# A change to a kernel

A Trainium2 kernel in raw Bass. Each change is traced through the code before it is run; then its result is given, and at the end why.

## The inputs

From the reference program:

~~~python
D_MODEL = 1024
BATCH = 1
SEQ = 512
DEPTH = 1
DEC_BATCH = 1
DEC_SEQ = 64
PAST_LEN = 1024
CHUNK = 64
D_MIX = D_MODEL
D_POOL = D_MIX // 2
POOL_WINDOWS = (2, 4, 8, 16)
N_POOL_GROUPS = len(POOL_WINDOWS)
POOL_GROUP_W = D_POOL // N_POOL_GROUPS
POOL_HIST = max(POOL_WINDOWS) - 1
D_FOX = D_MIX - D_POOL
FOX_HEADS = 8
FOX_HEAD_DIM = D_FOX // FOX_HEADS
Q_BLOCK = 128
N_MEM = 256
MEM_HEADS = 4
MEM_HEAD_DIM = D_MODEL // MEM_HEADS
D_FF = ((8 * D_MODEL // 3 + 127) // 128) * 128
CONV_W = 3
D_IN = D_POOL + 3 * D_FOX + FOX_HEADS
FORGET_BIAS = 3.0
EPS = 1e-6
kernel_name = 'hybrid_pool_fox_stream_encoder_step'
_drawn_inputs = setup_inputs
def setup_inputs(seed: int = 0) -> dict:
    key = jax.random.key(seed)
    ks = jax.random.split(key, 32)
    f32 = jnp.float32
    nrm = lambda k, shape, s: jax.random.normal(k, shape, f32) * s
    inp = {
        'x_prompt': nrm(ks[0], (BATCH, SEQ, D_MODEL), 1.0),
        'x_sample': nrm(ks[1], (DEC_BATCH, DEC_SEQ, D_MODEL), 1.0),
        'cache_fox_k': nrm(ks[2], (DEPTH, DEC_BATCH, PAST_LEN, FOX_HEADS, FOX_HEAD_DIM), 1.0),
        'cache_fox_v': nrm(ks[3], (DEPTH, DEC_BATCH, PAST_LEN, FOX_HEADS, FOX_HEAD_DIM), 1.0),
        'cache_fox_logf': jax.nn.log_sigmoid(FORGET_BIAS + nrm(ks[4], (DEPTH, DEC_BATCH, PAST_LEN, FOX_HEADS), 1.0)),
        'state_pool': nrm(ks[5], (DEPTH, DEC_BATCH, POOL_HIST, D_POOL), 1.0),
        'state_ffn_conv': nrm(ks[6], (DEPTH, DEC_BATCH, CONV_W - 1, D_FF), 1.0),
        'cache_mem_k': nrm(ks[7], (DEPTH, DEC_BATCH, N_MEM, MEM_HEADS, MEM_HEAD_DIM), 1.0),
        'cache_mem_v': nrm(ks[8], (DEPTH, DEC_BATCH, N_MEM, MEM_HEADS, MEM_HEAD_DIM), 1.0),
        'mem_prompt': nrm(ks[9], (BATCH, N_MEM, D_MODEL), 1.0),
        'g_mix': 1.0 + nrm(ks[10], (DEPTH, D_MODEL), 0.05),
        'w_in': nrm(ks[11], (DEPTH, D_MODEL, D_IN), D_MODEL ** -0.5),
        'b_f': FORGET_BIAS + nrm(ks[12], (DEPTH, FOX_HEADS), 0.5),
        'w_pool': nrm(ks[13], (DEPTH, N_POOL_GROUPS, POOL_GROUP_W, POOL_GROUP_W), POOL_GROUP_W ** -0.5),
        'pool_scale': 1.0 + nrm(ks[14], (DEPTH, D_POOL), 0.1),
        'w_o': nrm(ks[15], (DEPTH, D_MIX, D_MODEL), D_MIX ** -0.5),
        'g_xq': 1.0 + nrm(ks[16], (DEPTH, D_MODEL), 0.05),
        'g_mkv': 1.0 + nrm(ks[17], (DEPTH, D_MODEL), 0.05),
        'w_mq': nrm(ks[18], (DEPTH, D_MODEL, D_MODEL), D_MODEL ** -0.5),
        'w_mk': nrm(ks[19], (DEPTH, D_MODEL, D_MODEL), D_MODEL ** -0.5),
        'w_mv': nrm(ks[20], (DEPTH, D_MODEL, D_MODEL), D_MODEL ** -0.5),
        'w_mo': nrm(ks[21], (DEPTH, D_MODEL, D_MODEL), D_MODEL ** -0.5),
        'g_ffn': 1.0 + nrm(ks[22], (DEPTH, D_MODEL), 0.05),
        'w_up': nrm(ks[23], (DEPTH, D_MODEL, 2 * D_FF), D_MODEL ** -0.5),
        'conv_w': nrm(ks[24], (DEPTH, CONV_W, D_FF), CONV_W ** -0.5),
        'conv_b': nrm(ks[25], (DEPTH, D_FF), 0.01),
        'w_down': nrm(ks[26], (DEPTH, D_FF, D_MODEL), D_FF ** -0.5),
        'g_final': 1.0 + nrm(ks[27], (D_MODEL,), 0.05),
    }
    return inp
def setup_inputs(seed=0):
    import zlib
    import numpy as np
    out = dict(_drawn_inputs(seed))
    spreads = {}
    factors = {'cache_fox_logf': 3.535, 'g_xq': 8.0, 'conv_b': 8.0}
    for name, (base, spread) in spreads.items():
        noise = np.random.default_rng([zlib.crc32(name.encode()), seed]).standard_normal(out[name].shape)
        drawn = base * np.exp(spread * noise) if base else spread * noise
        out[name] = __import__('jax').numpy.asarray(drawn.astype(out[name].dtype))
    for name, factor in factors.items():
        out[name] = (out[name] * factor).astype(out[name].dtype)
    return out
~~~

## The kernel

This version passes the check below. Parts that the changes do not touch are left out, as marked.

~~~python
from contextlib import ExitStack
import concourse.bass as bass
from concourse import mybir
from concourse.alu_op_type import AluOpType as ALU
ACT = mybir.ActivationFunctionType
F32 = mybir.dt.float32
F32R = mybir.dt.float32r
X = mybir.AxisListType.X
P = 128
EPS = 1e-6
MASKED = -1e30
DMA_SCRATCH = 3072
class Tally:
    def __init__(self, sem):
        self.sem, self.now = sem, 0
# ... lines 16 to 18 left out
def build(nc, a, o):
    TP, D = a["x_prompt"].shape[1:]
    TS = a["x_sample"].shape[1]
    T = TP + TS
    H = T // 2
    KT = D // P
    PAST, HEADS, DH = a["cache_fox_k"].shape[2:]
    DFOX = HEADS * DH
    PAIRS = HEADS // 2
# ... lines 28 to 33 left out
    NT = TP // P
    CT = PAST // P
    KEYS = PAST + TS
# ... lines 37 to 42 left out
    W_V, W_QK, W_U, W_O, W_MK, W_MV, W_MQ, W_MO = 0, 4, 12, 16, 24, 32, 40, 48
    A_QK, A_U, A_O, A_MQ, A_MO = 0, 8, 16, 24, 32
    W_UP, W_DOWN, A_UP, A_DOWN = [], [], [], []
    w_all, a_all = 56, 40
    for _, nf in CHUNKS:
# ... lines 48 to 70 left out
    def fill_units(s):
        return range(UNIT_AT[s], UNIT_AT[s + 1]) if s < len(UNITS) else ()
# ... lines 73 to 77 left out
    decay_s_dram = nc.dram_tensor("decay_sample", (HEADS, KEYS), F32, kind="Internal").ap()
    ctx = ExitStack()
    with ctx:
# ... lines 81 to 94 left out
        w_hi = [place(f"w_hi{s}", [P, D], F32R) for s in range(2)]
        w_lo = [place(f"w_lo{s}", [P, D], F32R) for s in range(2)]
        flat_a = [place(f"a_{s}", [P, KT * T + P - TS], F32R) for s in ("hi", "lo")]
        a_hi, a_lo = (x[:, 0:KT * T].rearrange("p (k t) -> p k t", k=KT) for x in flat_a)
# ... lines 99 to 117 left out
        stat = place("stat", [P, 64])
# ... lines 119 to 132 left out
        own_both = place("own_both", [TS, HEADS, 2, DH], F32R)
# ... lines 134 to 136 left out
        k_hi = place("k_hi", [P, 2, T], F32R)
        k_lo = place("k_lo", [P, 2, T], F32R)
        k_new = place("k_new", [P, PAIRS, T])
# ... lines 140 to 161 left out
        log_s = place("log_s", [HEADS, KEYS])
        ones_row = place("ones_row", [HEADS, KEYS])
        cum_p = place("cum_p", [HEADS, TP])
        cum_s = place("cum_s", [HEADS, KEYS])
# ... lines 166 to 177 left out
        vs_sum = place("vs_sum", [TS, DFOX])
# ... lines 179 to 255 left out
        ps = [ctx.enter_context(nc.psum_tensor(f"ps{n}", [P, 2, 512], F32)) for n in range(4)]
        ACC, SC, OB = ps[0:2], ps[2], ps[3]
        TB = [ps[1][:, 0], ps[1][:, 1]]
        def sem(name):
            return ctx.enter_context(nc.semaphore(name))
        weight_landed = [sem("weight_landed0"), sem("weight_landed1")]
        weight_hi_ready, weight_lo_ready, weight_used = sem("weight_hi_ready"), sem("weight_lo_ready"), sem("weight_used")
        acc_free = sem("acc_free")
        half_done, half_hi_ready, half_free = sem("half_done"), sem("half_hi_ready"), sem("half_free")
# ... lines 265 to 279 left out
        weight_high_used = sem("weight_high_used")
        hs_hi_ready = sem("hs_hi_ready")
        vs_ready, vs_low, gate_low = sem("vs_ready"), sem("vs_low"), sem("gate_low")
        v_copied, v_free = sem("v_copied"), sem("v_free")
# ... lines 284 to 297 stand in the diff
        pv_done, o_hi_ready, o_free = sem("pv_done"), sem("o_hi_ready"), sem("o_free")
        vc_hi_ready, vc_ready = sem("vc_hi_ready"), sem("vc_ready")
        misc_landed, mem_landed = sem("misc_landed"), sem("mem_landed")
        wp_landed, wp_hi_ready, wp_ready = sem("wp_landed"), sem("wp_hi_ready"), sem("wp_ready")
# ... lines 302 to 329 left out
        def halves(acc):
            return acc[:, :, 0:H]
        def by_half(x):
            return x.rearrange("p (h t) -> p h t", h=2)
# ... lines 334 to 337 left out
        def project(slot, x_hi, x_lo, acc, feature_tiles, total, ready=None, late=1, first=0, last=None):
            last = total - 1 if last is None else last
            for k in feature_tiles:
# ... lines 341 to 343 left out
                for w, x in ((w_hi, x_hi), (w_hi, x_lo), (w_lo, x_hi)):
                    for h in range(2):
                        mm = nc.tensor.matmul(acc[:, h, 0:H], w[slot][:, c], x[:, k, h * H:h * H + H],
                                              start=(k == first and w is w_hi and x is x_hi),
                                              stop=(k == last and w is w_lo))
            if feature_tiles[-1] == last:
                mm.then_inc(weight_used, 1)
# ... lines 351 to 356 left out
        def round_weights(eng, n, slot, late=False):
            fewer = 16 * MEMORY_EARLY if late or (isinstance(n, int) and n >= W_MQ) else 0
            eng.wait_ge(weight_landed[slot], (n // 2) * 16 + 16 - fewer if isinstance(n, int) else n * 8 + (16 - 8 * slot - fewer))
            if not isinstance(n, int) or n >= 2:
                eng.wait_ge(weight_used, n - 1)
            nc.scalar.activation(w_hi[slot][:], w_raw[slot][:], ACT.Copy).then_inc(weight_hi_ready, 1)
        def rest_of_weights(eng, n, slot):
            eng.wait_ge(weight_hi_ready, n + 1)
            nc.vector.tensor_tensor(w_lo[slot][:], w_raw[slot][:], w_hi[slot][:].bitcast(F32),
                                    ALU.subtract).then_inc(weight_lo_ready, 1)
        def minus(out, x, hi):
            return nc.vector.tensor_tensor(out, x, hi, ALU.subtract)
        def scaled_minus(out, x, scale, hi):
            return nc.vector.scalar_tensor_tensor(out, x, scale, hi, ALU.mult, ALU.subtract)
        def f32(x):
            return x.bitcast(F32)
# ... lines 373 to 415 left out
        def half_task(i):
            n, half = W_QK + 2 + i // 2, i % 2
            return n, half, (n - W_QK) // 2, (n - W_QK) % 2
# ... lines 419 to 424 left out
        def hi_slots(x):
            return x[..., 1, :]
        def lo_slots(x):
            return x[..., 0, :]
        def by_head(x):
            return x.rearrange("p (h d) -> p h d", d=DH)
# ... lines 431 to 445 left out
        U_ORDER = [3, 2, 1, 0]
# ... lines 447 to 511 left out
        def _(sp):
# ... lines 513 to 526 left out
            def load(n, slot, source, shape=None):
                if not isinstance(n, int) or n >= 2:
                    sp.wait_ge(weight_lo_ready, n - 1)
# ... lines 530 to 555 left out
            for i in range(2 * KT):
                w = (a["w_mk"][0] if i < KT else a["w_mv"][0])[i % KT * P:i % KT * P + P, :]
                if i == 4:
                    sp.wait_ge(weight_used, W_O + KT)
                elif i != 5:
                    sp.wait_ge(weight_lo_ready, W_MK + i - (1 if i < 4 else 3))
                raw, landed, _ = memory_raw(i)
# ... lines 563 to 576 left out
        def _(pool):
# ... lines 578 to 584 left out
            nc.gpsimd.memset(stat[:], 1.0).then_inc(early_ready, 1)
# ... lines 586 to 606 left out
            nc.gpsimd.affine_select(out=causal[:], in_=causal[:], compare_op=ALU.is_ge, fill=MASKED, base=0,
                                    pattern=[[-1, P]], channel_multiplier=1).then_inc(masks_ready, 1)
            for t in range(16):
                nc.gpsimd.memset(early_count[:, t:t + 1], 1.0 / (t + 1))
            pool.wait_ge(cols_turned, 2)
            nc.gpsimd.memset(u_all[:, :, 0:NHIST], 0.0).then_inc(masks_ready, 1)
# ... lines 613 to 622 stand in the diff
                if j >= 1:
                    pool.wait_ge(scores_taken, ENTRIES * (j - 1) + NT * (h + 1))
                row = decay_p_dram[2 * j + h:2 * j + h + 1, :]
                pool.dma_start(decay_p[:, h, ROW:ROW + NT, :].rearrange("p c q -> p (c q)"),
                               row.partition_broadcast(P)).then_inc(decay_landed[h], 16)
            def expand_decay(j, h):
                pool.wait_ge(decay_landed[h], 16 * (j + 1))
                runs = decay_p[:, h]
                for t in (1, 2):
                    nc.gpsimd.tensor_copy(runs[:, RUN[t]:RUN[t] + t, :], runs[:, ROW:ROW + t, :])
                nc.gpsimd.tensor_tensor(runs[:, 0:ROW:NT - 1, :], runs[:, ROW:ROW + NT - 1, :],
                                        causal[:].unsqueeze(1).to_broadcast([P, NT - 1, P]), ALU.add)
                last = runs[:, ROW + NT - 1, :]
                nc.gpsimd.tensor_tensor(last, last, causal[:], ALU.add).then_inc(decay_ready[h], 1)
            def weights_low(n):
                pool.wait_ge(weight_hi_ready, n + 1)
                pool.wait_ge(weight_lo_ready, n)
# ... lines 640 to 642 left out
                ins.then_inc(weight_lo_ready, 1)
# ... lines 644 to 662 left out
            def load_sample(j):
                if j >= 1:
                    pool.wait_ge(scores_taken, ENTRIES * j)
                for h in range(2):
                    row = decay_s_dram[2 * j + h:2 * j + h + 1, :]
                    pool.dma_start(decay_s[h * DH:h * DH + DH, :], row.partition_broadcast(DH)).then_inc(decay_s_landed, 16)
# ... lines 669 to 675 left out
                if j >= 1:
                    pool.wait_ge(vc_ready, j)
                pool.dma_start(vc_raw[:], a["cache_fox_v"][0, 0, :, heads, :].rearrange("(c p) h d -> p c (h d)", p=P)).then_inc(cache_v_landed, 16)
# ... lines 679 to 688 stand in the diff
                    weights_low(W_QK + 2 * j + 3)
                    mask_sample(j)
                if j + 1 < PAIRS:
# ... lines 692 to 696 left out
                if j + 1 < PAIRS:
                    load_cache_v(j + 1)
                    weights_low(W_QK + 2 * j + 4)
                    expand_decay(j + 1, 0)
# ... lines 701 to 704 left out
            pool.wait_ge(acc_free, A_U + 1)
            window(nc.gpsimd, U_ORDER[0], after, sums_of(0)).then_inc(window_ready, 1)
            pool.wait_ge(turn_done, TURN[("P", N_ENTRIES - 4)] + 1)
            pool.wait_ge(acc_free, A_U + 2)
# ... lines 709 to 711 left out
            pool.wait_ge(weight_used, W_O)
# ... lines 713 to 721 left out
            pool.wait_ge(weight_used, W_O + KT)
# ... lines 723 to 732 left out
            pool.wait_ge(acc_free, A_UP[0])
# ... lines 734 to 738 left out
        def _(act):
# ... lines 740 to 743 left out
            def copy(out, x, scale=1.0):
                return nc.scalar.activation(out, x, ACT.Copy, scale=scale)
            act.wait_ge(early_ready, 2)
            nc.scalar.activation(stat[:, 60:61], stat[:, 61:62], ACT.Sqrt)
            def squares_of(t):
# ... lines 749 to 752 left out
                nc.scalar.activation(square[0:r, :], x_tok[0:r, t, :], ACT.Square,
                                     accum_out=stat[0:r, t:t + 1]).then_inc(x_squared, 1)
            def turned_hi(k):
                act.wait_ge(h_turned, k + 1)
                copy(a_hi[:, k, 0:TP], turn_bank(k), g_mix[:, k:k + 1]).then_inc(h_hi_ready, 1)
# ... lines 758 to 760 left out
            def normed_high(k):
                act.wait_ge(weight_used, k // 2 + 1)
                act.wait_ge(normed_made, k + 1)
                copy(a_hi[:, k, :], normed[:, k % 2, :]).then_inc(normed_hi, 1)
# ... lines 765 to 770 left out
            copy(w_hi[0][:, 0:DFOX], w_raw[0][:, 0:DFOX]).then_inc(weight_first_hi, 1)
            turned_hi(1)
            act.wait_ge(weight_landed[0], 16)
            copy(w_hi[0][:, DFOX:2 * DFOX], w_raw[0][:, DFOX:2 * DFOX]).then_inc(weight_hi_ready, 1)
# ... lines 775 to 811 left out
            for t in range(NT):
                bank, scale = ACC[t // 2][:, t % 2], stat[:, 48 + t:49 + t]
                copy(hi_slots(v_both[:, t]), by_head(bank), scale)
                copy(v_out[:, t, :], bank, scale).then_inc(v_copied, 1)
# ... lines 816 to 822 left out
            scale = stat[0:TS, 48 + NT:49 + NT]
            copy(hi_slots(own_both[:]), by_head(vs_sum[:]), scale)
            copy(v_out[0:TS, NT, :], vs_sum[:], scale).then_inc(v_copied, 1)
            def finish_q(j):
                n, b, acc = W_QK + 2 * j, j % 2, ACC[0]
                act.wait_ge(weight_used, n + 1)
                if j >= 2:
                    act.wait_ge(scores_done, ENTRIES * (j - 1))
                copy(by_half(q_hi[0:DH, b, 0:T]), halves(acc[0:DH]), QSCALE)
                for d, x in second_head(q_hi[DH:P, b], acc[DH:P]):
                    ins = copy(d, x, QSCALE)
                ins.then_inc(qk_hi_ready, 1)
# ... lines 835 to 842 stand in the diff
                    return
                b, acc = j % 2, ACC[0]
                if half == 0:
                    act.wait_ge(half_done, i // 2 + 1)
                else:
                    act.wait_ge(weight_used, n + 1)
                if keys:
                    c = slice(half * H, half * H + H)
                    copy(k_hi[:, b, c], acc[:, half, 0:H])
                    ins = copy(k_new[:, j, c], acc[:, half, 0:H])
                else:
                    if j >= 2:
                        act.wait_ge(scores_done, ENTRIES * (j - 1))
                    for d, x in query_pieces(q_hi[:, b], acc, half):
                        ins = copy(d, x, QSCALE)
                ins.then_inc(half_hi_ready, 1)
            round_weights(act, 6, 0)
# ... lines 860 to 865 stand in the diff
                    act.wait_ge(scores_taken, s + 1)
                    p = prob_p[:, prompt_slot(s), 0:keys_of(e)]
                    nc.scalar.activation(p, p, ACT.Exp, bias=fox_stat[:, s, 0:1], scale=-1.0,
                                         accum_out=fox_stat[:, s, 1:2]).then_inc(exp_done, 1)
                elif e == ENTRIES - 1:
# ... lines 871 to 873 left out
            for s in range(STEPS):
# ... lines 875 to 877 left out
                if e == 6 and j < PAIRS:
# ... lines 879 to 881 left out
                    copy(hi_slots(vc_both[:]), vc_raw[:].rearrange("p c (h d) -> p (c h) d", h=2)).then_inc(vc_hi_ready, 1)
# ... lines 883 to 917 left out
            def pool_result(n):
                g = U_ORDER[n]
                act.wait_ge(pool_done, n + 1)
                copy(by_half(b_hi[:, g, :]), halves(pool_bank(n)), pool_scale[:, g:g + 1]).then_inc(pool_hi_ready, 1)
# ... lines 922 to 962 left out
            def root(n, bank):
                act.wait_ge(mean_done, n)
                nc.scalar.activation(by_half(inv_rms[:]), bank[:, :, 0:H], ACT.Sqrt, bias=eps[:]).then_inc(root_done, 1)
            residual_steps(W_O, 0, 1)
            def memory_weights(i):
                raw, landed, count = memory_raw(i)
                act.wait_ge(landed, count)
                act.wait_ge(weight_lo_ready, W_MK + i - 1)
                act.wait_ge(weight_high_used, i - 1)
                copy(w_hi[i % 2][:], raw[:]).then_inc(weight_hi_ready, 1)
# ... lines 973 to 984 left out
            act.wait_ge(weight_used, W_MK + KT)
# ... lines 986 to 998 left out
            act.wait_ge(weight_used, W_MV + KT)
            for t in range(MT):
                copy(mv_hi[:, 0, t, :].rearrange("p (b c) -> p b c", b=2), ACC[t][:], stat[:, 20 + t:21 + t]).then_inc(kv_hi, 1)
            act.wait_ge(stored, 16 * 9)
            act.wait_ge(mk_turned, 4)
            for t in range(MT):
                act.wait_ge(kv_lo, t + 1)
                kept(t, ACC[t]).then_inc(kv_out, 1)
            def queries(k):
                act.wait_ge(acc_free, A_MQ + 1 + k)
# ... lines 1009 to 1021 left out
            def turned_hi(m):
# ... lines 1023 to 1025 left out
                else:
                    copy(mpt_hi[:], ACC[1][:]).then_inc(mt_hi, 1)
# ... lines 1028 to 1082 left out
            for t in range(NT + 1):
                r = P if t < NT else TS
                act.wait_ge(y_turned, t + 1)
                nc.scalar.activation(y_junk[0:r, :].rearrange("p (b c) -> p b c", b=2), final_bank(t)[0:r], ACT.Square,
                                     accum_out=stat[0:r, 40 + t:41 + t]).then_inc(y_squared, 1)
# ... lines 1088 to 1091 left out
        def _(dve):
            link = Tally(dve_link)
            add, mult, sub = ALU.add, ALU.mult, ALU.subtract
# ... lines 1095 to 1098 left out
            def turned_lo(k):
                dve.wait_ge(h_hi_ready, k + 1)
                scaled_minus(a_lo[:, k, 0:TP], turn_bank(k), g_mix[:, k:k + 1], f32(a_hi[:, k, 0:TP])).then_inc(h_lo_ready, 1)
            def normed_value(k):
                if k >= 2:
                    dve.wait_ge(normed_ready, k - 1)
                nc.vector.scalar_tensor_tensor(normed[:, k % 2, :], x_keep[:, k, :], g_mix[:, k:k + 1], inv_rms[:], mult,
                                               mult).then_inc(normed_made, 1)
            def normed_low(k):
                dve.wait_ge(normed_hi, k + 1)
                minus(a_lo[:, k, :], normed[:, k % 2, :], f32(a_hi[:, k, :])).then_inc(normed_ready, 1)
# ... lines 1110 to 1114 left out
            minus(w_lo[0][:, 0:DFOX], w_raw[0][:, 0:DFOX], f32(w_hi[0][:, 0:DFOX])).then_inc(weight_first_lo, 1)
            turned_lo(1)
            dve.wait_ge(hs_turned, 1)
            nc.vector.tensor_tensor(x_gained_s[:], SC[:, 0].rearrange("p (k t) -> p k t", k=KT),
                                    g_mix.unsqueeze(2).to_broadcast([P, KT, TS]), mult).then_inc(hs_gained, 1)
            dve.wait_ge(weight_hi_ready, 1)
            minus(w_lo[0][:, DFOX:2 * DFOX], w_raw[0][:, DFOX:2 * DFOX], f32(w_hi[0][:, DFOX:2 * DFOX])).then_inc(weight_lo_ready, 1)
# ... lines 1122 to 1138 left out
            nc.vector.reciprocal(stat[:, 48:48 + NT + 1], stat[:, 8:8 + NT + 1]).then_inc(x_scale, 1)
# ... lines 1140 to 1174 left out
            dve.wait_ge(weight_used, 4)
            nc.vector.tensor_copy(vs_sum[:], SC[TS:P, 0]).then_inc(vs_low, 1)
            dve.wait_ge(vs_low, 1)
            nc.vector.tensor_tensor(vs_sum[:], vs_sum[:], SC[0:TS, 0], add).then_inc(vs_ready, 1)
            def value_low(t):
                dve.wait_ge(v_copied, t + 1)
                scaled_minus(lo_slots(v_both[:, t]), by_head(ACC[t // 2][:, t % 2]), stat[:, 48 + t:49 + t],
                             f32(hi_slots(v_both[:, t]))).then_inc(v_free, 1)
# ... lines 1183 to 1185 left out
            nc.vector.tensor_copy(by_half(z[:]), OB[GATE_LO:GATE_LO + HEADS, :, 0:H]).then_inc(gate_low, 1)
            dve.wait_ge(gate_low, 1)
            nc.vector.scalar_tensor_tensor(by_half(z[:]), OB[0:HEADS, :, 0:H], b_f[:], by_half(z[:]), add,
# ... lines 1189 to 1191 left out
            rest_of_weights(dve, 5, 1)
            value_low(2)
            value_low(3)
            after(nc.vector.memset(ones_row[:], 1.0))
            dve.wait_ge(gate_act, 1)
            after(minus(logf[:], z_min[:], z_abs[:]))
            dve.wait_ge(gate_done, 2)
            nc.vector.tensor_copy(log_s[:, 0:PAST].rearrange("h (b t) -> h b t", b=2), SC[0:HEADS]).then_inc(gate_dve, 1)
# ... lines 1200 to 1209 stand in the diff
                scaled_minus(by_half(q_lo[0:DH, b, 0:T]), halves(acc[0:DH]), QSCALE, by_half(f32(q_hi[0:DH, b, 0:T])))
                for (d, x), (hi, _) in zip(second_head(q_lo[DH:P, b], acc[DH:P]), second_head(q_hi[DH:P, b], acc[DH:P])):
                    ins = scaled_minus(d, x, QSCALE, f32(hi))
                ins.then_inc(acc_free, 1)
            def finish_k(j):
                b, acc = j % 2, ACC[j == 0]
                dve.wait_ge(qk_hi_ready, 2 * j + 2)
                minus(by_half(k_lo[:, b, :]), halves(acc), by_half(f32(k_hi[:, b, :]))).then_inc(acc_free, 1)
            def finish_half(i):
                n, half, j, keys = half_task(i)
                b, acc = j % 2, ACC[0]
                if n >= W_U:
                    g = U_ORDER[n - W_U]
                    if half == 0:
                        dve.wait_ge(half_done, i // 2 + 1)
                        ins = nc.vector.tensor_copy(u_all[:, g, NHIST:NHIST + H], acc[:, 0, 0:H])
                    else:
                        dve.wait_ge(weight_used, n + 1)
                        nc.vector.tensor_copy(u_all[:, g, NHIST + H:NHIST + TP], acc[:, 1, 0:TP - H])
                        ins = nc.vector.tensor_copy(u_all[:, g, U_S:U_S + TS], acc[:, 1, TP - H:H])
                else:
                    dve.wait_ge(half_hi_ready, i + 1)
                    if keys:
                        c = slice(half * H, half * H + H)
                        ins = minus(k_lo[:, b, c], acc[:, half, 0:H], f32(k_hi[:, b, c]))
                    else:
                        for (d, x), (hi, _) in zip(query_pieces(q_lo[:, b], acc, half), query_pieces(q_hi[:, b], acc, half)):
                            ins = scaled_minus(d, x, QSCALE, f32(hi))
                ins.then_inc(acc_free if half else half_free, 1)
            def finish_u(n, slot):
                g, acc = U_ORDER[n], ACC[slot]
                dve.wait_ge(weight_used, W_U + n + 1)
# ... lines 1242 to 1251 stand in the diff
                    finish_half(i)
                if s < N_ENTRIES:
                    dve.wait_ge(scores_done, s + 1)
# ... lines 1255 to 1261 left out
                    elif e in (0, NT):
# ... lines 1263 to 1302 left out
                if out is not None:
# ... lines 1304 to 1315 left out
                    if m < OUTPUTS - 1:
                        dst = o_sum[j_o % 2][m // 2 * DH:m // 2 * DH + DH, m % 2 * wide:m % 2 * wide + wide]
                        ins = nc.vector.tensor_tensor(dst.rearrange("p (g q) -> p g q", q=q), x, bank[0:DH, :, 1], mult)
                    else:
                        for h in range(2):
                            ins = nc.vector.tensor_tensor(o_sum[j_o % 2][h * DH:h * DH + DH, TP:T], x[:, h], bank[0:DH, h, 1], mult)
                    ins.then_inc(o_free, 1)
                if pair_after(s) == PAIRS - 1:
# ... lines 1324 to 1329 stand in the diff
                    rest_of_weights(dve, n, n % 2)
            def mix(n):
                g = U_ORDER[n]
# ... lines 1333 to 1340 left out
                nc.vector.scalar_tensor_tensor(d[:, w - 1:TP], total[:, NHIST + w - 1:NHIST + TP], 1.0 / w,
                                               u[:, NHIST + w - 1:NHIST + TP], mult, sub)
# ... lines 1343 to 1346 left out
                nc.vector.tensor_tensor(d[:, 0:w - 1], d[:, 0:w - 1], u[:, c], sub).then_inc(diff_ready, 1)
# ... lines 1348 to 1350 left out
            def pool_result(n):
                g = U_ORDER[n]
                dve.wait_ge(pool_hi_ready, n + 1)
                scaled_minus(by_half(b_lo[:, g, :]), halves(pool_bank(n)), pool_scale[:, g:g + 1],
                             by_half(f32(b_hi[:, g, :]))).then_inc(acc_free, 1)
# ... lines 1356 to 1364 left out
            dve.wait_ge(acc_free, A_U + 4)
# ... lines 1366 to 1384 left out
            def residual_steps(w0, first, gain, lo, hi):
                nc.vector.memset(square_sum[:], 0.0).then_inc(sum_ready, 1)
                with dve.Fori(0, KT // 2) as i:
                    for c in range(2):
                        k = i * 2 + c
                        rest_of_weights(dve, k + (w0 + 2), c)
                        dve.wait_ge(weight_used, k + (w0 + 1))
                        x = flat(x_t, k)
                        nc.vector.tensor_tensor(by_half(x), by_half(x), halves(ACC[c]), add).then_inc(acc_free, 1)
                        dve.wait_ge(acc_free, k + ((A_O if first == 0 else A_MO) + 1))
                        nc.vector.tensor_tensor(gained[:], x, gain[:, bass.ds(k, 1)].to_broadcast([P, T]),
                                                mult).then_inc(gained_ready, 1)
# ... lines 1397 to 1406 left out
            def memory_weights(i):
                dve.wait_ge(weight_hi_ready, W_MK + i + 1)
                dve.wait_ge(weight_used, W_MK + i - 1)
                minus(w_lo[i % 2][:], memory_raw(i)[0][:], f32(w_hi[i % 2][:])).then_inc(weight_lo_ready, 1)
# ... lines 1411 to 1413 left out
            nc.vector.reciprocal(stat[:, 20:22], stat[:, 18:20]).then_inc(mem_stat_dve, 1)
# ... lines 1415 to 1434 left out
            def queries(k):
                dve.wait_ge(weight_used, W_MQ + 1 + k)
                dve.wait_ge(mq_ready, k)
                nc.vector.tensor_tensor(by_half(gained[:]), halves((SC, OB)[k % 2]), by_half(inv_rms[:]), mult).then_inc(acc_free, 1)
# ... lines 1439 to 1441 left out
                scaled_minus(b_lo[:, k, :], gained[:], MSCALE, f32(b_hi[:, k, :])).then_inc(mq_ready, 1)
                rest_of_weights(dve, W_MQ + 2 + k, k % 2)
            def maxima(s):
# ... lines 1445 to 1447 left out
                nc.vector.tensor_scalar(mem_stat[0:r, n, 4:8], mem_stat[0:r, n, 0:4], -1.0, None, mult).then_inc(ms_max, 1)
# ... lines 1449 to 1456 left out
            def turned_lo(m):
# ... lines 1458 to 1461 left out
                else:
                    minus(mpt_lo[:], ACC[1][:], f32(mpt_hi[:])).then_inc(mt_ready, 1)
# ... lines 1464 to 1509 left out
            for k, (f0, nf) in enumerate(CHUNKS):
                with dve.Fori(0, nf) as i:
# ... lines 1512 to 1514 left out
                    dve.wait_ge(weight_used, i * 2 + (W_UP[k] + 1))
                    acc = ACC[0]
                    nc.vector.tensor_tensor(gate[:, 2:2 + H], acc[:, 0, 0:H], inv_rms[:, 0:H], mult)
                    nc.vector.tensor_tensor(gate[:, 2 + H:2 + TP], acc[:, 1, 0:TP - H], inv_rms[:, H:TP], mult)
                    nc.vector.tensor_tensor(gate[:, GAP + 2:TE], acc[:, 1, TP - H:H], inv_rms[:, TP:T], mult).then_inc(acc_free, 1)
# ... lines 1520 to 1522 left out
                    dve.wait_ge(acc_free, i * 2 + (A_UP[k] + 1))
# ... lines 1524 to 1527 left out
                    nc.vector.scalar_tensor_tensor(conv_b[:, 2:TE], gate[:, 1:TE - 1], par[:, 1:2], conv_a[:, 2:TE],
                                                   mult, add).then_inc(conv_second, 1)
                    dve.wait_ge(conv_second, i + (f0 + 1))
                    nc.vector.scalar_tensor_tensor(conv_a[:, 2:TE], gate[:, 0:TE - 2], par[:, 0:1], conv_b[:, 2:TE],
                                                   mult, add).then_inc(conv_ready, 1)
                    dve.wait_ge(weight_used, i * 2 + (W_UP[k] + 2))
                    nc.vector.tensor_tensor(by_half(up_b[:]), halves(ACC[1]), by_half(inv_rms[:]), mult).then_inc(acc_free, 1)
                    dve.wait_ge(acc_free, i * 2 + (A_UP[k] + 2))
                    dve.wait_ge(silu_ready, f + 1)
                    nc.vector.tensor_tensor(hidden[:, 0:TP], silu[:, 0:TP], up_b[:, 0:TP], mult)
                    nc.vector.tensor_tensor(hidden[:, TP:T], silu[:, GAP:GAP + TS], up_b[:, TP:T], mult).then_inc(hidden_ready, 1)
# ... lines 1539 to 1541 left out
                def down(k_, n, c):
                    dve.wait_ge(weight_used, n + 1)
                    x = flat(x_t, k_)
                    nc.vector.tensor_tensor(by_half(x), by_half(x), halves(ACC[c]), add).then_inc(acc_free, 1)
# ... lines 1546 to 1554 left out
            for t in range(NT + 1):
# ... lines 1556 to 1558 left out
                nc.vector.scalar_tensor_tensor(y_tok[0:r, t, :].rearrange("p (b c) -> p b c", b=2), final_bank(t)[0:r],
                                               stat[0:r, 56 + t:57 + t], g_final[0:r, :].rearrange("p (b c) -> p b c", b=2),
                                               mult, mult).then_inc(y_ready, 1)
        @block.tensor
        def _(pe):
            mm, turn = nc.tensor.matmul, nc.tensor.transpose
# ... lines 1565 to 1579 left out
            def values(k):
                n, sub = W_V + k // 2, k % 2
                if k == 0:
                    pe.wait_ge(weight_first_lo, 1)
                else:
                    pe.wait_ge(weight_lo_ready, n + 1)
# ... lines 1586 to 1597 left out
                if sub == 1:
                    ins.then_inc(weight_used, 1)
# ... lines 1600 to 1634 left out
            for k in range(KT):
                pe.wait_ge(normed_ready, k + 1)
                for w, x in ((wf_both, a_hi), (wf_hi, a_lo)):
                    for h in range(2):
                        ins = mm(OB[:, h, 0:H], w[:, k, :], x[:, k, h * H:h * H + H],
                                 start=(k == 0 and x is a_hi), stop=(k == KT - 1 and x is a_lo))
            ins.then_inc(gate_done, 1)
            pe.wait_ge(weight_lo_ready, W_QK + 1)
            pe.wait_ge(v_free, 2)
            project(0, a_hi, a_lo, ACC[0], range(KT), KT)
            pe.wait_ge(vs_ready, 1)
            for c in range(CT):
                ins = turn(SC[0:HEADS, c // 4, c % 4 * P:c % 4 * P + P], cl_tok[:, c, :], ident[:])
            ins.then_inc(gate_done, 1)
# ... lines 1649 to 1656 stand in the diff
                        pe.wait_ge(scores_taken, s - 1)
                    else:
                        pe.wait_ge(gate_dve, 3)
                    if e == 0:
                        pe.wait_ge(acc_free, A_QK + 2 * j + 2)
                    bank, w = SC[:, s % 2], keys_of(e)
                    if e < 2 * NT:
                        c = Q_AT[e // NT] + e % NT * P
                        c = slice(c, c + P)
                        for q, kk in ((q_hi, k_hi), (q_hi, k_lo), (q_lo, k_hi)):
                            ins = mm(bank[:, 0:w], q[:, b, c], kk[:, b, 0:w], start=(q is q_hi and kk is k_hi), stop=(q is q_lo))
                    elif e < ENTRIES - 1:
                        c = slice((e - 2 * NT) * 512, (e - 2 * NT) * 512 + 512)
                        pe.wait_ge(turn_ready, TURN[("K", j, 1)] + 1)
                        for q, kk in ((q_hi, kc_hi), (q_hi, kc_lo), (q_lo, kc_hi)):
                            ins = mm(bank, q[:, b, TP:TP + P], kk[:, c], start=(q is q_hi and kk is kc_hi), stop=(q is q_lo))
                    else:
                        for q, kk in ((q_hi, k_hi), (q_hi, k_lo), (q_lo, k_hi)):
                            ins = mm(bank[:, 0:TS], q[:, b, TP:TP + P], kk[:, b, TP:T], start=(q is q_hi and kk is k_hi), stop=(q is q_lo))
                    ins.then_inc(scores_done, 1)
                for t in turns_of(s):
# ... lines 1678 to 1683 stand in the diff
                            ins = turn(TB[t % 2][:, c * P:c * P + P], kc_raw[:, what[2] * 4 + c, :], ident[:])
                    else:
                        e_t = what[1] % ENTRIES
# ... lines 1687 to 1692 left out
                            n_t = 4 if e_t < ENTRIES - 1 else 0
                        for c in range(n_t):
                            ins = turn(TB[t % 2][:, c * P:c * P + P], p[:, c * P:c * P + P], ident[:])
# ... lines 1696 to 1718 stand in the diff
                        pe.wait_ge(acc_free, A_U + 2)
                    project(0, a_hi, a_lo, ACC[0], LAST_FILL[e], KT)
                for g in values_of(s):
# ... lines 1722 to 1725 left out
                    if eg in (0, 2, 4, 6, 8) and output_bank_free(n) is not None:
# ... lines 1727 to 1742 left out
                    if ends_output(g):
                        pe.wait_ge(inverse_ready, n + 1)
                        _, q = output_parts(n)
# ... lines 1746 to 1753 left out
            pe.wait_ge(weight_lo_ready, W_U + 4)
            pe.wait_ge(turn_ready, len(TURNS))
            project(1, a_hi, a_lo, ACC[1], range(KT), KT)
            def pool_map(n):
                g, bank = U_ORDER[n], pool_bank(n)
                pe.wait_ge(diff_lo_ready, n + 1)
                pe.wait_ge(acc_free, A_U + 4 + max(n - 1, 0))
# ... lines 1761 to 1798 left out
            pe.wait_ge(weight_lo_ready, W_O + 1)
            pe.wait_ge(acc_free, A_U + 3)
# ... lines 1801 to 1811 left out
            def project_all(w0, a0, x_hi, x_lo, total=KT, rounds=KT // 2, ready=None, late=1, second=None):
                with pe.Fori(0, rounds) as i:
                    for c in range(2):
                        pe.wait_ge(weight_lo_ready, i * 2 + (w0 + c + 1))
                        pe.wait_ge(acc_free, i * 2 + (a0 + c - 1))
# ... lines 1817 to 1819 left out
            pe.wait_ge(acc_free, A_O)
            parts = [(0, k) for k in range(GROUPS)] + [(1, k) for k in (*range(GROUPS, KT), *range(GROUPS))]
            for i, (c, k) in enumerate(parts):
                if (c, k) == (1, GROUPS):
                    pe.wait_ge(weight_lo_ready, W_O + 2)
# ... lines 1825 to 1828 left out
            def memory_tile(n, slot, banks, k):
# ... lines 1830 to 1836 left out
                pe.wait_ge(weight_lo_ready, n + 1)
# ... lines 1838 to 1841 left out
                ins.then_inc(weight_used, 1)
# ... lines 1843 to 1845 left out
            pe.wait_ge(acc_free, A_O + KT)
# ... lines 1847 to 1862 left out
            def queries(k):
                pe.wait_ge(weight_lo_ready, W_MQ + k + 1)
                if k < 2:
                    pe.wait_ge(mk_ready, 2 * k + 2)
                else:
                    pe.wait_ge(acc_free, A_MQ + k - 1)
                project(k % 2, a_hi, a_lo, (SC, OB)[k % 2], range(KT), KT)
            def scores(s):
# ... lines 1871 to 1873 left out
                elif s == SAMPLE:
                    pe.wait_ge(mk_ready, 8)
                    pe.wait_ge(acc_free, A_MQ + KT)
# ... lines 1877 to 1900 left out
            def memory_values(m):
# ... lines 1902 to 1904 left out
                elif m == 2:
                    pe.wait_ge(acc_free, A_MQ + KT)
# ... lines 1907 to 1956 left out
            pe.wait_ge(weight_lo_ready, W_MO + 1)
# ... lines 1958 to 1965 left out
            pe.wait_ge(weight_lo_ready, W_MO + 2)
# ... lines 1967 to 1970 left out
            output_part(0, range(KT), 1).then_inc(weight_used, 1)
            output_part(1, range(6, KT), 0)
            output_part(1, range(KT), 1).then_inc(weight_used, 1)
            project_all(W_MO + 2, A_MO + 2, b_hi, b_lo, rounds=KT // 2 - 1)
            for c in range(2):
                pe.wait_ge(weight_lo_ready, W_UP[0] + c + 1)
# ... lines 1977 to 2003 left out
def declare(nc, shapes):
    a = {n: nc.dram_tensor(f"in_{n}", shapes[n], F32, kind="ExternalInput").ap() for n in _INS}
    depth, batch, _, heads, dh = shapes['cache_fox_k']
    _, tp, d = shapes['x_prompt']
# ... lines 2008 to 2029 left out
~~~

## The check

Each version is built for the chip and then run in the instruction-level simulator with its race detector on. The run must end, and the outputs must be finite and agree with the reference within bounds. A version can fail by a data race, a semaphore race, a deadlock, NaN or inf, wrong values, a read of memory that it has not written, or a refusal by the build. The simulator fills memory that was never written with NaN and refuses most reads of bytes that still belong to an earlier tile. The race detector takes semaphore waits and drains, with what follows from them, as order. Queue order serves between TensorE's matmuls and transposes, except in the row-tile case below; on another engine it does not order a compute instruction's write after an earlier compute instruction's read, whatever the distance. It also counts as data races, when nothing orders them, two engines on one PSUM bank and 32-partition quadrant, reads included; two matmuls from different row tiles of one tiling mode into one bank and quadrant; and two Pool instructions in which different Q7 cores both read or both write the same 16 partitions, the cores being counted from each operand's start partition. A wait on an engine's compute instruction covers its earlier compute instructions. Most reads of SBUF or PSUM bytes last written under another tensor's name are refused, padding included.

## Change 1, to the kernel above

~~~diff
--- before.py
+++ after.py
@@ -284,14 +284,14 @@
         window_ready, hs_lo_ready = sem("window_ready"), sem("hs_lo_ready")
         wf_hi_ready, wf_ready = sem("wf_hi_ready"), sem("wf_ready")
         gate_done, gate_act, gate_dve = sem("gate_done"), sem("gate_act"), sem("gate_dve")
-        cum_ready, cum_stored = sem("cum_ready"), sem("cum_stored")
+        cum_ready, cum_stored, cum_stored_s = sem("cum_ready"), sem("cum_stored"), sem("cum_stored_s")
         decay_landed = [sem("decay_landed0"), sem("decay_landed1")]
         decay_s_landed = sem("decay_s_landed")
         decay_ready, decay_s_ready = [sem("decay_ready0"), sem("decay_ready1")], sem("decay_s_ready")
         o_aux_ready, o_part = sem("o_aux_ready"), sem("o_part")
         o_low_ready, o_low_last = sem("o_low_ready"), sem("o_low_last")
         cache_k_landed, cache_v_landed = sem("cache_k_landed"), sem("cache_v_landed")
-        qk_hi_ready = sem("qk_hi_ready")
+        qk_hi_ready, first_keys_copied = sem("qk_hi_ready"), sem("first_keys_copied")
         scores_done, scores_taken = sem("scores_done"), sem("scores_taken")
         exp_done, inverse_ready = sem("exp_done"), sem("inverse_ready")
         turn_done, turn_hi_ready, turn_ready = sem("turn_done"), sem("turn_hi_ready"), sem("turn_ready")
@@ -613,10 +613,9 @@
             pool.wait_ge(v_copied, NT + 1)
             pool.dma_start(o["fox_v_prompt"][0, 0].rearrange("(t p) h d -> p t (h d)", p=P), v_out[:, 0:NT, :]).then_inc(stored, 16)
             pool.dma_start(o["fox_v_sample"][0, 0].rearrange("t h d -> t (h d)"), v_out[0:TS, NT, :]).then_inc(stored, 16)
-            pool.wait_ge(cum_ready, 2)
+            pool.wait_ge(cum_ready, 1)
             pool.dma_start(decay_p_dram, cum_p[:]).then_inc(cum_stored, 16)
-            pool.dma_start(decay_s_dram, cum_s[:]).then_inc(cum_stored, 16)
-            pool.wait_ge(cum_stored, 32)
+            pool.wait_ge(cum_stored, 16)
             pool.wait_ge(stored, 32)
             pool.wait_ge(x_saved, 16)
             def load_decay(j, h):
@@ -679,10 +678,13 @@
             load_decay(0, 0)
             load_decay(0, 1)
             load_cache_k(0)
+            pool.wait_ge(cum_ready, 2)
+            pool.dma_start(decay_s_dram, cum_s[:]).then_inc(cum_stored_s, 16)
+            pool.wait_ge(v_free, NT + 1)
+            expand_decay(0, 1)
+            pool.wait_ge(cum_stored_s, 16)
+            load_sample(0)
             load_cache_v(0)
-            pool.wait_ge(v_free, NT + 1)
-            load_sample(0)
-            expand_decay(0, 1)
             mask_sample(0)
             for j in range(PAIRS):
                 if j >= 1:
@@ -835,8 +837,7 @@
             def finish_k(j):
                 n, b, acc = W_QK + 2 * j + 1, j % 2, ACC[j == 0]
                 act.wait_ge(weight_used, n + 1)
-                copy(by_half(k_hi[:, b, :]), halves(acc))
-                copy(by_half(k_new[:, j, :]), halves(acc)).then_inc(qk_hi_ready, 1)
+                copy(by_half(k_hi[:, b, :]), halves(acc)).then_inc(qk_hi_ready, 1)
             def finish_half(i):
                 n, half, j, keys = half_task(i)
                 if n >= W_U:
@@ -860,6 +861,8 @@
             finish_q(0)
             finish_k(0)
             round_weights(act, 7, 1)
+            act.wait_ge(acc_free, A_QK + 2)
+            copy(by_half(k_new[:, 0, :]), halves(ACC[1])).then_inc(first_keys_copied, 1)
             def exponentials(s):
                 j, e = divmod(s, ENTRIES)
                 if e < 2 * NT:
@@ -1200,10 +1203,6 @@
             nc.vector.tensor_copy(log_s[:, PAST:KEYS], logf[:, TP:T]).then_inc(gate_dve, 1)
             dve.wait_ge(gate_dve, 3)
             nc.vector.tensor_tensor_scan(cum_p[:], ones_row[:, 0:TP], logf[:, 0:TP], 0.0, mult, sub).then_inc(cum_ready, 1)
-            nc.vector.tensor_tensor_scan(cum_s[:], ones_row[:], log_s[:], 0.0, mult, sub).then_inc(cum_ready, 1)
-            dve.wait_ge(v_copied, NT + 1)
-            scaled_minus(lo_slots(own_both[:]), by_head(vs_sum[:]), stat[0:TS, 48 + NT:49 + NT],
-                         f32(hi_slots(own_both[:]))).then_inc(v_free, 1)
             def finish_q(j):
                 b, acc = j % 2, ACC[0]
                 dve.wait_ge(qk_hi_ready, 2 * j + 1)
@@ -1242,10 +1241,13 @@
                 nc.vector.tensor_copy(u_all[:, g, NHIST:NHIST + H], acc[:, 0, 0:H])
                 nc.vector.tensor_copy(u_all[:, g, NHIST + H:NHIST + TP], acc[:, 1, 0:TP - H])
                 nc.vector.tensor_copy(u_all[:, g, U_S:U_S + TS], acc[:, 1, TP - H:H]).then_inc(acc_free, 1)
+            finish_q(0)
             rest_of_weights(dve, 6, 0)
-            finish_q(0)
+            dve.wait_ge(v_copied, NT + 1)
+            scaled_minus(lo_slots(own_both[:]), by_head(vs_sum[:]), stat[0:TS, 48 + NT:49 + NT],
+                         f32(hi_slots(own_both[:]))).then_inc(v_free, 1)
             finish_k(0)
-            rest_of_weights(dve, 7, 1)
+            nc.vector.tensor_tensor_scan(cum_s[:], ones_row[:], log_s[:], 0.0, mult, sub).then_inc(cum_ready, 1)
             for s in range(STEPS):
                 j, e = divmod(s, ENTRIES)
                 for i in halves_after(s):
@@ -1324,6 +1326,8 @@
                     dve.wait_ge(o_hi_ready, PAIRS)
                     minus(b_lo[:, GROUPS + PAIRS - 1, :], o_sum[(PAIRS - 1) % 2][:],
                           f32(b_hi[:, GROUPS + PAIRS - 1, :])).then_inc(o_low_last, 1)
+                if s == 1:
+                    rest_of_weights(dve, 7, 1)
                 n = weights_after(s)
                 if n is not None and n >= W_U + 2:
                     dve.wait_ge(weight_lo_ready, n)
@@ -1649,8 +1653,28 @@
             pe.wait_ge(weight_lo_ready, W_QK + 2)
             pe.wait_ge(v_free, 4)
             project(1, a_hi, a_lo, ACC[1], range(KT), KT)
+            def fill(s):
+                for u in fill_units(s):
+                    n, half, _, _ = half_task(u // KT)
+                    k = u % KT
+                    if k == 0:
+                        if half == 0:
+                            pe.wait_ge(weight_lo_ready, n + 1)
+                        if n == W_QK + 2:
+                            pe.wait_ge(acc_free, A_QK + 1)
+                        elif half == 0:
+                            pe.wait_ge(half_free, n - W_QK - 2)
+                        else:
+                            pe.wait_ge(acc_free, A_QK + n - W_QK)
+                    for w, x in ((w_hi, a_hi), (w_hi, a_lo), (w_lo, a_hi)):
+                        ins = mm(ACC[0][:, half, 0:H], w[n % 2][:, k * P:k * P + P], x[:, k, half * H:half * H + H],
+                                 start=(k == 0 and w is w_hi and x is a_hi), stop=(k == KT - 1 and w is w_lo))
+                    if k == KT - 1:
+                        ins.then_inc(weight_used if half else half_done, 1)
             for s in range(STEPS):
                 j, e = divmod(s, ENTRIES)
+                if s == 0:
+                    fill(0)
                 if s < N_ENTRIES:
                     b = j % 2
                     if s >= 2:
@@ -1678,6 +1702,8 @@
                     what = TURNS[t]
                     if t >= 2:
                         pe.wait_ge(turn_ready, t - 1)
+                    else:
+                        pe.wait_ge(first_keys_copied, 1)
                     if what[0] == "K":
                         pe.wait_ge(cache_k_landed, 16 * (what[1] + 1))
                         for c in range(4):
@@ -1696,23 +1722,8 @@
                         if n_t == 0:
                             ins = turn(TB[t % 2][0:TS, 0:P], p[:, 0:TS], ident[:])
                     ins.then_inc(turn_done, 1)
-                for u in fill_units(s):
-                    n, half, _, _ = half_task(u // KT)
-                    k = u % KT
-                    if k == 0:
-                        if half == 0:
-                            pe.wait_ge(weight_lo_ready, n + 1)
-                        if n == W_QK + 2:
-                            pe.wait_ge(acc_free, A_QK + 2)
-                        elif half == 0:
-                            pe.wait_ge(half_free, n - W_QK - 2)
-                        else:
-                            pe.wait_ge(acc_free, A_QK + n - W_QK)
-                    for w, x in ((w_hi, a_hi), (w_hi, a_lo), (w_lo, a_hi)):
-                        ins = mm(ACC[0][:, half, 0:H], w[n % 2][:, k * P:k * P + P], x[:, k, half * H:half * H + H],
-                                 start=(k == 0 and w is w_hi and x is a_hi), stop=(k == KT - 1 and w is w_lo))
-                    if k == KT - 1:
-                        ins.then_inc(weight_used if half else half_done, 1)
+                if s > 0:
+                    fill(s)
                 if j == PAIRS and e in LAST_FILL:
                     if e == 0:
                         pe.wait_ge(weight_lo_ready, W_U + 3)
~~~

### Trace

1. The diff, in order.
 - Semaphores `cum_stored_s` and `first_keys_copied` are new.
 - Pool stores `cum_p` after `cum_ready` 1 and waits `cum_stored` 16.
 - Pool stores `cum_s` later on `cum_stored_s`; `expand_decay(0, 1)`, `load_sample(0)` and `load_cache_v(0)` change places.
 - ACT `finish_k` loses its copy to `k_new`, which comes back after `round_weights(act, 7, 1)`, reading ACC[1].
 - DVE moves the `cum_s` scan, the `own_both` low part, the low part of weight 6, and the low part of weight 7 (now at s == 1).
 - PE gets `fill(s)`, run before the scores at s = 0, with `acc_free` A_QK+1 for weight 6; turns 0 and 1 wait for `first_keys_copied`.

2. New semaphores. `cum_stored_s` gets one DMA increment of 16 and a wait for 16. `first_keys_copied` gets one ACT increment and a wait for 1. Neither has a second incrementer or a clear in the printed lines, so no intermediate value can satisfy them.

3. Cumulative sums. DVE passes `dve.wait_ge(gate_dve, 3)`, scans `cum_p` and raises `cum_ready` to 1. Pool stores `cum_p`, waits 16 and loads decay rows. Is DRAM read before it lands? The `cum_stored` 16 wait closes this for `decay_p_dram`. For `decay_s_dram`, the store follows `cum_ready` 2, and `load_sample(0)` follows `pool.wait_ge(cum_stored_s, 16)`. The Trainium skill's DMA page says only the full 16 means landed data, and both waits use the full count. Another printed wait on `cum_stored` 32 does not exist.

4. Inputs of the moved `cum_s` scan. `log_s` is complete at `gate_dve` 3, already waited on this engine; `ones_row` was written through `after(...)`. Its output is read by the Pool store only after `cum_ready` 2. The scan's increments are both DVE's and in order, 1 then 2.

5. Could a buffer sharing bytes with `log_s`, `ones_row` or `cum_s` be written sooner now? `load_decay(0, 0)`, `load_decay(0, 1)` and `load_cache_k(0)` formerly followed `cum_ready` 2 and now follow only 1. Their targets are `decay_p` and the cache key buffer. The placement addresses are left out, so an overlap is not shown. `load_cache_v(0)` and `load_sample(0)` still come after the store of `cum_s` has landed. `expand_decay(0, 1)` still comes after `v_free` NT+1, and also after `cum_ready` 2.

6. DVE's own reordering: `q_lo` is now written before `vs_sum` is read for `own_both`, and `k_lo` before the scan. Both orders touch differently named tensors. The old order would have needed a wait on DVE's earlier read if they shared bytes, and `qk_hi_ready` 1 and 2 do not supply one; so sharing does not follow from the code. `own_both` high and `vs_sum` are covered by `v_copied` NT+1 and the earlier `vs_ready` chain.

7. ACC[1] and the late copy. ACT copies `k_hi` from ACC[1], raising `qk_hi_ready` to 2. DVE `finish_k(0)` waits 2 and reads ACC[1], raising `acc_free` to 2. ACT then waits `acc_free` A_QK+2 = 2 and reads ACC[1] again. Do ACT and DVE meet in one bank? The two waits put the three reads in a chain, as the skill's PSUM page requires for one bank and quadrant.

8. TB is ps[1], the same banks as ACC[1]. Turn 0 writes bank 0 and turn 1 bank 1; both wait `first_keys_copied` 1. Turn 2 waits `turn_ready` 1 and follows turn 0 on PE, and so on. The old protection was `acc_free` 2; the new copy is covered by the new wait. Other uses of ps[1] by PE come much later, behind the turns.

9. `k_new[:, 0, :]` is now ready after `qk_hi_ready` 2, not with it. Does a reader rely on that? No reader of `k_new` is printed. For pairs 1 to 3 the later copies in `finish_half` signal `half_hi_ready`, and a wait on any of those covers the earlier ACT copy of pair 0. A reader waiting only for `qk_hi_ready` cannot be shown. Score matmuls use `k_hi`, which is complete at `qk_hi_ready` 2.

10. `fill(0)` before score 0. Unit 0 has n = 6, half 0, k = 0: waits `weight_lo_ready` 7 and `acc_free` 1. The value 7 comes from DVE `rest_of_weights(dve, 6, 0)`, right after `finish_q(0)`. ACC[0] was read by ACT, then by DVE after `qk_hi_ready` 1, and `acc_free` 1 closes both readers. Half 1 of n = 6 needs the same event. For n = 7, half 0 waits `half_free` 1 and half 1 waits `acc_free` 3, unchanged. Each half starts its group in its own bank of ps[0], and score 0 uses SC, so start flags do not cross.

11. Weight 7. ACT rounds it after `weight_used` 6; DVE makes `w_lo[1]` at the end of s = 1, raising `weight_lo_ready` from 7 to 8. Pool's `weights_low(8)` waits `weight_lo_ready` 8, so the order of increments stays single. SP's load of weight 9 waits `weight_lo_ready` 8, so raw slot 1 is not overwritten under the DVE read. Writing `w_lo[1]` is after weight 5's use through `weight_hi_ready` 8.

12. Can PE want weight 7 before DVE ends s = 1? DVE needs `scores_done` 2. Weight 7 begins at unit 16. UNIT_AT is left out; n = 6 to 11 alone give 96 units over roughly 44 steps (ENTRIES is 11 for NT = 4), so unit 16 falls several steps in if they are spread. A cycle would need 17 units in steps 0 and 1, and the printed code does not show that.

13. Wider cycle. Pool now waits `cum_ready` 2, hence `finish_k(0)` on DVE, ACT `finish_k(0)`, and PE `weight_used` 6. PE needs `weight_lo_ready` 6 and `v_free` 4, both from earlier DVE work. ACT's rounding of weight 6 needs `weight_used` 5, then `finish_q(0)`. None of these needs Pool's decay loads. ACT's wait for `acc_free` 2 needs only DVE `finish_k(0)`, which sits before any exponential. PE's score 0 needs `acc_free` 2 and `gate_dve` 3. The chain ends.

14. Legality: the moved instructions keep their engines and operand forms; the ACT copy reads fp32 PSUM into an fp32 SBUF tensor. No buffer grows.

15. Weighing. The riskiest new access is ACT's late read of ACC[1] against DVE and the turns; `act.wait_ge(acc_free, A_QK + 2)` and `pe.wait_ge(first_keys_copied, 1)` close it. What remains is a possible race from hidden placement under the earlier decay and key loads, or a hidden reader of `k_new`. The printed lines point to a pass.

Verdict before the run: it passes the check (chance of passing: 78 in 100).

### Result

The version passed the check. It also gave the right result on a Trainium2 chip.

## Why change 1 passed

A near version failed with a data race:

~~~text
PsumBankConflict: PSUM bank conflict (core 0): DVE READ(ps1) and the earlier Activation READ(ps1) both use PSUM bank 2, partitions 0-31, and nothing orders them: the earlier instruction is Activation instruction #61 and engine DVE is only synchronized with Activation instructions through #60.
Prior Instruction I-879 : ACT Activation out=[dt.float32@k_new_87_set:[[2304, 128], [1, 576]]] in=[dt.float32@ps1_set:[[1024, 128], [512, 2], [1, 288]], 0, 1, 0] func=ActivationFunctionType.Copy  update:S[first_keys_copied]++1
[cut]
~~~

From that version to this one:

~~~diff
--- before.py
+++ after.py
@@ -679,5 +679,4 @@
             load_decay(0, 1)
             load_cache_k(0)
-            load_cache_v(0)
             pool.wait_ge(cum_ready, 2)
             pool.dma_start(decay_s_dram, cum_s[:]).then_inc(cum_stored_s, 16)
@@ -686,4 +685,5 @@
             pool.wait_ge(cum_stored_s, 16)
             load_sample(0)
+            load_cache_v(0)
             mask_sample(0)
             for j in range(PAIRS):
@@ -839,5 +839,4 @@
                 act.wait_ge(weight_used, n + 1)
                 copy(by_half(k_hi[:, b, :]), halves(acc)).then_inc(qk_hi_ready, 1)
-                copy(by_half(k_new[:, j, :]), halves(acc)).then_inc(first_keys_copied, 1)
             def finish_half(i):
                 n, half, j, keys = half_task(i)
@@ -863,4 +862,6 @@
             finish_k(0)
             round_weights(act, 7, 1)
+            act.wait_ge(acc_free, A_QK + 2)
+            copy(by_half(k_new[:, 0, :]), halves(ACC[1])).then_inc(first_keys_copied, 1)
             def exponentials(s):
                 j, e = divmod(s, ENTRIES)
~~~

The easiest place to break is PSUM tensor `ps1`. ACT reads it twice, as before: for `k_hi`, then for `k_new`. Now only the first copy carries `qk_hi_ready`, so DVE's `dve.wait_ge(qk_hi_ready, 2 * j + 2)` (value 2 for j = 0) covers only that one.

The rule comes from the check, and the PSUM page of the Trainium skill agrees: two engines on one bank and quadrant need an order, reads included. `act.wait_ge(acc_free, A_QK + 2)` supplies it, since A_QK is 0 and DVE's `finish_k(0)` raises `acc_free` to 2 after reading the bank.

The near version had the `k_new` copy inside `finish_k`, after the signalled copy and without that wait. Its message names the pair: a DVE read of `ps1` and Activation instruction #61, the `k_new` copy, with DVE synchronized only through #60. In the kernel before the change, `qk_hi_ready` stood on the `k_new` copy, so the same wait covered both reads.

The next writers of `ps1` are the turns. `pe.wait_ge(first_keys_copied, 1)` holds turns 0 and 1 behind the late copy, and PE order carries the rest. A run without that wait: not run.

The trace in hindsight. The forecast was right, and step 7 decided it, with step 8 for the turns.

Step 12 is false in "A cycle would need 17 units in steps 0 and 1". For the `scores_done` 2 wait that it tests, `fill(1)` stands after score 1's increment, so only `fill(0)` counts and 17 units would be needed in step 0 alone. Its 96 units, 11 entries and 44 steps recount correctly.

Steps 5, 9 and 12 rested partly on left-out lines (placement, readers of `k_new`, `UNIT_AT`), and step 8 on later uses of `ps1` that are partly unprinted. The pass settles those doubts for the checker's run, and the chip gave the right result.

To carry over. When a completion increment moves to the first of two reads of a PSUM bank, check that the second read is ordered against the other engine's read as well as against the next write to that bank.
